# A change to a kernel

A Trainium2 kernel in Tile. Each change is traced through the code before it is run; then its result is given, and at the end why.

## The reference

~~~python
import jax, jax.numpy as jnp
from jax import lax
import numpy as np
D_MODEL = 1024
BATCH = 1
SEQ = 2048
DEPTH = 2
CHUNK = 64
PLE_DIM = 256
N_A = DEPTH // 2
N_B = DEPTH - N_A
POOL_WINDOWS = (2, 4, 8, 16)
N_POOL_GROUPS = len(POOL_WINDOWS)
POOL_GROUP_DIM = D_MODEL // N_POOL_GROUPS
POOL_WMAX = max(POOL_WINDOWS)
SB_HEADS = 16
SB_HEAD_DIM = D_MODEL // SB_HEADS
SB_SCALE = SB_HEAD_DIM ** -0.5
Q_BLOCK = 128
EPS = 1e-6
kernel_name = "yoco_pool_stickbreaking_hybrid"
def rms_norm(x, g):
    xf = x.astype(jnp.float32)
    y = xf * lax.rsqrt(jnp.mean(xf * xf, axis=-1, keepdims=True) + EPS)
    return (y * g.astype(jnp.float32)).astype(x.dtype)
def pool_mixer(h, w_in, w_group, scale, w_out):
    B, S, _ = h.shape
    u, z = jnp.split(h @ w_in, 2, axis=-1)
    u = u.reshape(B, S, N_POOL_GROUPS, POOL_GROUP_DIM)
    uf = u.astype(jnp.float32)
    cs = jnp.cumsum(uf, axis=1)
    cs_ext = jnp.pad(cs, ((0, 0), (POOL_WMAX, 0), (0, 0), (0, 0)))
    pos1 = jnp.arange(1, S + 1)
    means = []
    for g, w in enumerate(POOL_WINDOWS):
        lo = cs_ext[:, POOL_WMAX - w: POOL_WMAX - w + S, g]
        cnt = jnp.minimum(pos1, w).astype(jnp.float32)[None, :, None]
        means.append((cs[:, :, g] - lo) / cnt)
    pooled = (jnp.stack(means, axis=2) - uf).astype(h.dtype)
    mixed = jnp.einsum('bsgc,gcd->bsgd', pooled, w_group).reshape(B, S, D_MODEL) * scale
    return (mixed * jax.nn.silu(z)) @ w_out
def split_heads(t):
    B, S, _ = t.shape
    return t.reshape(B, S, SB_HEADS, SB_HEAD_DIM).transpose(0, 2, 1, 3)
def stick_breaking_attention(q, k, v):
    S = q.shape[2]
    outs = []
    for blk in range(S // Q_BLOCK):
        t0 = blk * Q_BLOCK
        L = t0 + Q_BLOCK
        logits = jnp.einsum('bhtd,bhsd->bhts', q[:, :, t0:L], k[:, :, :L]).astype(jnp.float32) * SB_SCALE
        t_idx = t0 + jnp.arange(Q_BLOCK)[:, None]
        s_idx = jnp.arange(L)[None, :]
        mask = s_idx < t_idx
        log_keep = jnp.where(mask, jax.nn.log_sigmoid(-logits), 0.0)
        later = lax.cumsum(log_keep, axis=log_keep.ndim - 1, reverse=True) - log_keep
        log_a = jax.nn.log_sigmoid(logits) + later
        a = jnp.where(mask, jnp.exp(log_a), 0.0)
        outs.append(jnp.einsum('bhts,bhsd->bhtd', a.astype(v.dtype), v[:, :, :L]))
    return jnp.concatenate(outs, axis=2)
def setup_inputs(seed: int = 0) -> dict:
    key = jax.random.key(seed)
    ks = jax.random.split(key, 20)
    D, C = D_MODEL, POOL_GROUP_DIM
    f32 = jnp.float32
    def nrm(k, shape, fan_in, gain=1.0):
        return jax.random.normal(k, shape, f32) * (gain * fan_in ** -0.5)
    def gain(k, shape):
        return 1.0 + 0.05 * jax.random.normal(k, shape, f32)
    return {
        "x": jax.random.normal(ks[0], (BATCH, SEQ, D), f32),
        "p": jax.random.normal(ks[1], (DEPTH, BATCH, SEQ, PLE_DIM), f32),
        "a_norm": gain(ks[2], (N_A, D)),
        "a_w_in": nrm(ks[3], (N_A, D, 2 * D), D),
        "a_w_group": nrm(ks[4], (N_A, N_POOL_GROUPS, C, C), C),
        "a_scale": gain(ks[5], (N_A, D)),
        "a_w_out": nrm(ks[6], (N_A, D, D), D, 0.5),
        "kv_norm": gain(ks[7], (D,)),
        "w_kv": nrm(ks[8], (D, 2 * D), D),
        "k_norm": gain(ks[9], (SB_HEAD_DIM,)),
        "b_norm": gain(ks[10], (N_B, D)),
        "b_w_in": nrm(ks[11], (N_B, D, 2 * D), D),
        "b_q_norm": gain(ks[12], (N_B, SB_HEAD_DIM)),
        "b_w_out": nrm(ks[13], (N_B, D, D), D, 0.5),
        "ple_w": nrm(ks[14], (DEPTH, PLE_DIM, D), PLE_DIM, 0.5),
        "ple_gate_w": nrm(ks[15], (DEPTH, D, D), D),
    }
def reference(x, p, a_norm, a_w_in, a_w_group, a_scale, a_w_out, kv_norm, w_kv, k_norm,
              b_norm, b_w_in, b_q_norm, b_w_out, ple_w, ple_gate_w):
    B, S, _ = x.shape
    k_sh = v_sh = None
    for i in range(DEPTH):
        if i < N_A:
            h = rms_norm(x, a_norm[i])
            x = x + pool_mixer(h, a_w_in[i], a_w_group[i], a_scale[i], a_w_out[i])
        else:
            j = i - N_A
            if j == 0:
                kv_in = rms_norm(x, kv_norm)
                k_all, v_all = jnp.split(kv_in @ w_kv, 2, axis=-1)
                k_sh = rms_norm(split_heads(k_all), k_norm)
                v_sh = split_heads(v_all)
            h = rms_norm(x, b_norm[j])
            q, z = jnp.split(h @ b_w_in[j], 2, axis=-1)
            q = rms_norm(split_heads(q), b_q_norm[j])
            o = stick_breaking_attention(q, k_sh, v_sh)
            o = o.transpose(0, 2, 1, 3).reshape(B, S, D_MODEL)
            x = x + (o * jax.nn.silu(z)) @ b_w_out[j]
        x = x + (p[i] @ ple_w[i]) * jax.nn.sigmoid(x @ ple_gate_w[i])
    return x
_drawn_inputs = setup_inputs
def setup_inputs(seed=0):
    import zlib
    import numpy as np
    out = dict(_drawn_inputs(seed))
    spreads = {}
    factors = {'a_norm': 3.169,
     'a_scale': 4.426,
     'kv_norm': 6.002,
     'k_norm': 8.0,
     'b_norm': 5.954,
     'b_q_norm': 8.0}
    for name, (base, spread) in spreads.items():
        noise = np.random.default_rng([zlib.crc32(name.encode()), seed]).standard_normal(out[name].shape)
        drawn = base * np.exp(spread * noise) if base else spread * noise
        out[name] = __import__('jax').numpy.asarray(drawn.astype(out[name].dtype))
    for name, factor in factors.items():
        out[name] = (out[name] * factor).astype(out[name].dtype)
    return out
~~~

## The kernel

This version passes the check below. Parts that the changes do not touch are left out, as marked.

~~~python
import itertools
from contextlib import ExitStack
import concourse.bass as bass
import concourse.tile as tile
from concourse import mybir
from concourse._compat import with_exitstack
from concourse.masks import make_identity
F32 = mybir.dt.float32
F32R = mybir.dt.float32r
AF = mybir.ActivationFunctionType
ALU = mybir.AluOpType
AX = mybir.AxisListType
P = 128
D = 1024
S = 2048
KT = D // P
NH = 16
HD = 64
PLE = 256
W5 = 512
NSUB = S // W5
EPS = 1e-6
WIN = (2, 4, 8, 16)
STEPS = 22
HALO = 16
def f(ap):
    return ap.bitcast(F32)
@with_exitstack
def trunk_kernel(ctx, tc, x, xt, pt0, wut, cols, heads, zin, grp, aout, agate, aple,
                 bq, kv, bz, bout, bgate, bple, outt):
    nc = tc.nc
    V, A, G, T = nc.vector, nc.scalar, nc.gpsimd, nc.tensor
    cp = ctx.enter_context(tc.tile_pool(name="cp", bufs=1))
    dram = ctx.enter_context(tc.tile_pool(name="dram", bufs=1, space=bass.MemoryType.DRAM))
    ident = cp.tile([P, P], F32, name="ident")
    make_identity(nc, ident)
    ones = cp.tile([P, 1], F32, name="ones")
    V.memset(ones, 1.0)
    neghalf = cp.tile([P, 8], F32, name="neghalf")
    V.memset(neghalf, -0.5)
    rcnt = cp.tile([P, 4, HALO], F32, name="rcnt")
# ... lines 42 to 45 left out
    g_a = cp.tile([P, KT], F32, name="g_a")
    gains = cp.tile([P, 3 * KT], F32, name="gains")
    g_s, g_b, g_kv = (gains[:, i * KT : (i + 1) * KT] for i in range(3))
    gqk = cp.tile([P, 1], F32, name="gqk")
    r2all = cp.tile([P, NSUB, 4], F32, name="r2all")
    r2s = [r2all[:, s, :] for s in range(NSUB)]
    x2d = [[dram.tile([P, W5], F32, name=f"x2d{s}_{o}") for o in range(KT)] for s in range(NSUB)]
    x2p = [[dram.tile([P, 2, W5], F32, name=f"x2p{s}_{o}") for o in range(KT)] for s in range(NSUB - 1)]
    zd = [[dram.tile([P, W5], F32, name=f"zd{s}_{o}") for o in range(KT)] for s in range(NSUB)]
    qd = [[dram.tile([P, 2, W5], F32, name=f"qd{s}_{m}") for m in range(NH // 2)] for s in range(NSUB)]
    kd = [[dram.tile([P, 2, W5], F32, name=f"kd{s}_{m}") for m in range(NH // 2)] for s in range(NSUB)]
    vd = [[dram.tile([8, P, 4, P], F32, name=f"vd{s}_{b}") for b in range(2)] for s in range(NSUB)]
    ve = [[dram.tile([4, W5], F32, name=f"ve{s}_{b}") for b in range(2)] for s in range(NSUB)]
    wod = [dram.tile([P, 2, 2, 4, P], F32, name=f"wod{o}") for o in range(KT)]
    wgd = [dram.tile([P, 2, 2, 4, P], F32, name=f"wgd{o}") for o in range(KT)]
    wzd = [dram.tile([P, 2, 2, 4, P], F32, name=f"wzd{o}") for o in range(KT)]
    wld = [dram.tile([P, 2, 2, P], F32, name=f"wld{o}") for o in range(KT)]
    def rsqrt_mean(out_ap, ss, n, pool, tag):
        w = ss.shape[-1]
        ms = pool.tile([P, w], F32, tag=tag + "ms", name="ms")
        G.tensor_scalar(out=ms, in0=ss, scalar1=1.0 / n, scalar2=EPS, op0=ALU.mult, op1=ALU.add)
        G.tensor_tensor(out=out_ap, in0=ms, in1=neghalf[:, 0:w], op=ALU.pow)
    state = {"w": 0, "first": True, "raw": 0, "u": 0, "d": 0, "pin": True, "mid": None}
    split_once = {}
    pend = []
    def queue(**io_):
        ins = nc.sync.dma_start(**io_)
        if state["pin"]:
            tc.keep_in_program_order(ins)
        return ins
    def stored_late():
        now, pend[:] = list(pend), []
        for fn in now:
            fn()
    class Weights:
        def __init__(self, src, kts, c0, n, gain=None, kept=None, stay=lambda ins: ins):
            self.src, self.c0, self.n, self.gain, self.kept, self.stay = src, c0, n, gain, kept, stay
            self.kk = min(W5 // n, kts)
            self.units, self.raws = [], {}
            self.k0s = list(range(0, kts, self.kk))
        def part(self, half):
            return self.k0s if len(self.k0s) <= 4 and not half else self.k0s[4 * half : 4 * half + 4]
        def reread(self):
            if (self.kept, self.c0, 0) in split_once and not self.units:
                for k0 in self.part(0):
                    state["u"] += 1
                    self.units.append(wp[state["u"] % 2].tile([P, 2, self.kk, self.n], F32R, tag="wpair", name="wpair"))
                    queue(out=f(self.units[-1]), in_=split_once[self.kept, self.c0, k0])
        def fetch(self, half=0):
            for k0 in self.part(half):
                if (self.kept, self.c0, k0) in split_once:
                    continue
                state["raw"] += 1
                if state["raw"] % 3:
                    raw = io.tile([P, self.kk, self.n], F32, tag="io", name="wraw")
                else:
                    raw = wraw.tile([P, self.kk, self.n], F32, tag="wraw", name="wraw")
                queue(out=raw, in_=self.src[self.c0 // self.n, k0 // self.kk])
                self.raws[k0] = raw
        def convert(self, half=0):
            kk, n, gain, kept, c0 = self.kk, self.n, self.gain, self.kept, self.c0
            self.reread()
            for k0 in self.part(half):
# ... lines 109 to 111 left out
                pr = wp[state["u"] % 2].tile([P, 2, kk, n], F32R, tag="wpair", name="wpair")
# ... lines 113 to 125 left out
                if kept is not None:
                    d = split_once[kept, c0, k0] = dram.tile([P, 2, kk, n], F32, name=f"{kept}_{c0}_{k0}")
                    pend.append(lambda d=d, pr=pr: queue(out=d, in_=f(pr)))
    def wst(units, kt, hl, c0, n=P):
        kk = units[0].shape[2]
        return units[kt // kk][:, hl, kt % kk, c0 : c0 + n]
    def product(pss_, units, acts, c0s, order=None, beside=(), begin=True, end=True):
        beside = iter(beside)
        order = order or range(len(acts))
        for kt in order:
# ... lines 136 to 148 left out
    io = ctx.enter_context(tc.tile_pool(name="io", bufs=10))
    act = ctx.enter_context(tc.tile_pool(name="act", bufs=18))
    wboth = ctx.enter_context(tc.tile_pool(name="wboth", bufs=6))
    psboth = ctx.enter_context(tc.tile_pool(name="psboth", bufs=2, space=bass.MemoryType.PSUM))
    def pair(nm):
        return act.tile([P, 2, W5], F32R, tag="act", name=nm)
    def load_q(c, h):
        qa = io.tile([P, W5], F32R, tag="io", name="qa")
        qb = io.tile([P, W5], F32R, tag="io", name="qb")
        rows = qd[c][h // 2][h % 2 * HD : (h % 2 + 1) * HD]
        for l in range(2):
            nc.sync.dma_start(out=f(qa)[l * HD : (l + 1) * HD], in_=rows[:, l])
            nc.sync.dma_start(out=f(qb)[(1 - l) * HD : (2 - l) * HD], in_=rows[:, l])
        return qa, qb
    def load_k(kc, h):
        kk = io.tile([P, W5], F32R, tag="io", name="kk")
        rows = kd[kc][h // 2][h % 2 * HD : (h % 2 + 1) * HD]
        for l in range(2):
            nc.sync.dma_start(out=f(kk)[l * HD : (l + 1) * HD], in_=rows[:, l])
        return kk
    def load_v(kc, h):
        vv = io.tile([P, 4, P], F32R, tag="io", name="vv")
        nc.sync.dma_start(out=f(vv), in_=vd[kc][h // 8][h % 8])
        return vv
    def stored(src):
        units = []
        for u in [src[:, 0], src[:, 1]] if len(src.shape) == 5 else [src]:
            pr = wboth.tile([P, 2, u.shape[2], P], F32R, tag="wpair", name="wpair")
            nc.sync.dma_start(out=f(pr), in_=u)
            units.append(pr)
        return units
    early = {"v": [], "s": []}
    with ExitStack() as st:
        wraw = st.enter_context(tc.tile_pool(name="wraw", bufs=3))
        wpair = st.enter_context(tc.tile_pool(name="wpair", bufs=6))
        wp = (wpair, wboth)
        t2 = st.enter_context(tc.tile_pool(name="t2", bufs=2))
        psd = st.enter_context(tc.tile_pool(name="psd", bufs=4, space=bass.MemoryType.PSUM))
        pst = st.enter_context(tc.tile_pool(name="pst", bufs=2, space=bass.MemoryType.PSUM))
        def dense():
            state["d"] += 1
            return (psd if state["d"] % 3 else psboth).tile([P, W5], F32, tag="psd", name="psd")
        def turned():
            return pst.tile([P, 4, P], F32, tag="pst", name="pst")
        def tmp(nm):
            return t2.tile([P, W5], F32, tag="tmp", name=nm, bufs=8)
        hp = st.enter_context(tc.tile_pool(name="hp", bufs=1))
        halo = [[hp.tile([P, HALO], F32, name=f"halo{o}_{i}") for i in range(2)] for o in range(KT)]
        for o in range(KT):
            V.memset(halo[o][0], 0.0)
        def bcast(r, nm, rb=None):
            ps = turned()
            for j in range(4):
                ins = T.transpose(ps[:, j, :], r[:, j : j + 1].to_broadcast([P, P]), ident)
                if j == 0:
                    tc.keep_in_program_order(ins)
            if rb is None:
                rb = t2.tile([P, W5], F32, tag="rb", name="rb" + nm, bufs=1)
            A.copy(out=rb, in_=ps.rearrange("q j t -> q (j t)"))
            return rb
        def split(pr, src, lo):
            A.copy(out=pr[:, 0], in_=src)
            lo.tensor_tensor(out=pr[:, 1], in0=src, in1=f(pr[:, 0]), op=ALU.subtract)
        lag = []
        late = []
        def settle():
            while late:
                late.pop(0)()
        chunk = [{"zs": {}, "m": {}, "fold": {}} for _ in range(NSUB)]
        def load_x(s, q):
            xs = chunk[s].setdefault("xs", [])
            for o in (2 * q, 2 * q + 1):
                xin = io.tile([P, W5], F32, tag="io", name="xin")
                where = dict(out=xin, in_=xt[o * P : (o + 1) * P, s * W5 : (s + 1) * W5])
                if s or o:
                    queue(**where)
                else:
                    tc.keep_in_program_order(nc.scalar.dma_start(**where))
                xs.append(xin)
        def load_tokens(s, q):
            xn = pair("xn") if s else t2.tile([P, 2, W5], F32R, tag="t4", name="xn", bufs=4)
            xn = f(xn).rearrange("q e n -> q (e n)")
            t0 = s * W5 + q * P
            queue(out=xn, in_=x[0, t0 : t0 + P, :])
            chunk[s].setdefault("xn", []).append(xn)
        def prep(s):
            stay = (lambda ins: ins) if s else tc.keep_in_program_order
            xs, col = chunk[s]["xs"], chunk[s].setdefault("x", [])
            parts = t2.tile([P, 4], F32, tag="parts", name="parts")
            def squares(q):
                xn = chunk[s]["xn"][q]
                stay(A.activation(out=xn, in_=xn, func=AF.Square, accum_out=parts[:, q : q + 1]))
            def norm():
                r = t2.tile([P, 4], F32, tag="rx", name="rx")
                rsqrt_mean(r, parts, D, t2, "x")
                chunk[s]["r"] = r
            def all_squares():
                for q in range(4):
                    squares(q)
                    if q == 3:
                        norm()
                    yield
            if not s:
                chunk[0]["squares"] = all_squares()
            for o in range(KT):
                low = (lambda: None) if s else first_weights(o)
                pr = pair("xp")
                stay(A.copy(out=pr[:, 0], in_=xs[o]))
# ... lines 257 to 265 left out
        def load_first(g):
            wz0["c0"] = D + g * 256
            tc.keep_in_program_order(nc.scalar.dma_start(out=g_a, in_=cols[:, 0:KT]))
            for q in range(4):
                raw = (wraw if q < 3 else io).tile([P, 2, 256], F32, tag="wraw" if q < 3 else "io", name="wraw")
                queue(out=raw, in_=zin[4 + g, q])
                wz0["raw"].append(raw)
                load_x(0, q)
                if not q:
                    wz0["gs"] = load_gains()
        def first_weights(o):
            q, j = o // 2, o % 2
            raw, ga = wz0["raw"][q], g_a[:, o : o + 1]
            if not j:
                state["u"] += 1
                wz0["pair"].append(wp[state["u"] % 2].tile([P, 2, 2, 256], F32R, tag="wpair", name="wpair"))
# ... lines 282 to 284 left out
            def low():
                tc.keep_in_program_order(
                    V.scalar_tensor_tensor(out=pr[:, 1, j], in0=raw[:, j], scalar=ga, in1=f(pr[:, 0, j]),
                                           op0=ALU.mult, op1=ALU.subtract))
            def store():
                d = split_once["wi", wz0["c0"], 2 * q] = dram.tile([P, 2, 2, 256], F32, name=f"wz0_{q}")
                queue(out=d, in_=f(pr))
            if j:
                late.append(store)
            return low
        def first_beside():
            raws, wg = chunk[0]["fold"].pop(3)
            lead, folded = prep(0), fold(3, raws, wg)
            next(lead)
            next(lead)
            def behind():
                for kt in range(KT):
                    next(lead, None)
                    if kt == 4:
                        maps[3].convert()
                        wg.extend(maps[3].units)
                    if kt > 2:
                        next(folded, None)
                    if kt == 7:
                        maps[2].convert()
                    yield
                yield from folded
            return behind()
        def load_fold(g):
            raws = []
            wg = []
            for ct in range(2):
                raw = f(pair("uraw")).rearrange("q e n -> q (e n)")
                c0 = g * 256 + ct * P
                queue(out=raw, in_=wut[c0 : c0 + P, :])
                raws.append(raw)
            if g < 3:
                maps[g] = Weights(grp[g], 2, 0, 256, stay=tc.keep_in_program_order)
                maps[g].fetch()
            return raws, wg
        def fold(g, raws, wg):
            units = chunk[0].setdefault("wu", {})[g] = []
            wts = []
            stay = tc.keep_in_program_order
            def across(i):
                wt = pair("wt")
                src = raws[i % 2][:, i // 2 * W5 : (i // 2 + 1) * W5]
                stay(A.copy(out=wt[:, 0], in_=src))
                stay(V.tensor_tensor(out=wt[:, 1], in0=src, in1=f(wt[:, 0]), op=ALU.subtract))
                wts.append(wt)
            def mapped(i):
# ... lines 336 to 345 left out
                pr = wp[state["u"] % 2].tile([P, 2, 2, 256], F32R, tag="wpair", name="wpair")
# ... lines 347 to 352 left out
                d = split_once["wi", g * 256, 2 * i] = dram.tile([P, 2, 2, 256], F32, name=f"wu_{g}_{i}")
                pend.append(lambda: queue(out=d, in_=f(pr)))
            for i in range(4):
                across(i)
# ... lines 357 to 362 left out
        def turning(g):
            chunk[0]["fold"][g] = folded = fold(g, *chunk[0]["fold"][g])
            for kt in range(KT):
                if kt == 2:
                    maps[g].convert()
                if 2 < kt < 7:
                    next(folded)
                yield
        def second_beside(g):
            folded = chunk[0]["fold"].pop(g)
            if g == 2:
                folded = fold(g, *folded)
            for kt in range(KT):
                if g == 2 or kt > 3:
                    next(folded, None)
                if g == 2:
                    next(chunk[0]["squares"], None)
                yield
        def run_z(s, g, wz):
            ck = chunk[s]
            beside = ()
            if not s and g == 3:
                beside = first_beside()
                wz = wz0["pair"]
            elif not s and g:
                beside = turning(g - 1)
            pss2 = [dense(), dense()]
            product(pss2, wz, ck["x"], (0, P), range(KT), beside)
            settle()
            if not s and g == 3:
                ck["z3"] = pss2
                return
            if "rb" not in ck:
                ck["rb"] = bcast(ck["r"], "x")
            gate_of(ck, g, pss2)
        def gate_of(ck, g, pss2):
            zs = []
            for k in range(2):
                zr, sg = tmp("zr"), tmp("sg")
                V.tensor_tensor(out=zr, in0=pss2[k], in1=ck["rb"], op=ALU.mult)
                A.activation(out=sg, in_=zr, func=AF.Sigmoid)
                G.tensor_tensor(out=zr, in0=zr, in1=sg, op=ALU.mult)
                zs.append(zr)
            ck["zs"][g] = zs
        def run_u(s, g, wu):
            ck, win = chunk[s], WIN[g]
            pss2 = [dense(), dense()]
            product(pss2, wu or ck["wu"].pop(g), ck["x"], (0, P), None, second_beside(g - 1) if g and not s else ())
            if "z3" in ck:
                ck["rb"] = bcast(ck["r"], "x")
                gate_of(ck, g, ck.pop("z3"))
            for k in range(2):
                o = 2 * g + k
                ub = t2.tile([P, HALO + W5], F32, tag="ub", name="ub", bufs=2)
# ... lines 417 to 420 left out
                while sh < win:
                    nx = t2.tile([P, HALO + W5], F32, tag="us", name="us", bufs=2)
# ... lines 423 to 429 left out
                if s == 0:
                    t0 = t2.tile([P, HALO], F32, tag="t0", name="t0", bufs=1)
# ... lines 432 to 438 left out
                else:
                    split(pr, po, V)
        def whole(prs, nm):
            ts = []
            for pr in prs:
                ts.append(tmp(nm))
                G.tensor_tensor(out=ts[-1], in0=f(pr[:, 0]), in1=f(pr[:, 1]), op=ALU.add)
            return ts
        def run_o(s, b, wo):
            ck = chunk[s]
            ts = whole(ck["x"][2 * b : 2 * b + 2], "ta")
            pss2 = [dense(), dense()]
            if b < 2:
                product(pss2, wo, ck["m"], (0, P), [6, 7, 4, 5, 2, 3], end=False)
                if not b:
                    ck["o"] = pss2, wo, ts
                    return
                for (pss2, wo, ts), b in ((ck.pop("o"), 0), ((pss2, wo, ts), 1)):
                    product(pss2, wo, ck["m"], (0, P), [0, 1], begin=False)
                    residual(s, ts, pss2)
# ... lines 459 to 461 left out
        def residual(s, ts, pss2):
            ck = chunk[s]
            for t, ps in zip(ts, pss2):
                V.tensor_tensor(out=t, in0=ps, in1=t, op=ALU.add)
            for t in ts:
                pr = pair("x1")
                split(pr, t, V)
                ck.setdefault("x1", []).append(pr)
        def load_p(s):
            col = []
            for k in range(2):
                pin = io.tile([P, W5], F32, tag="io", name="pin")
                queue(out=pin, in_=pt0[0, k * P : (k + 1) * P, s * W5 : (s + 1) * W5])
                pr = pair("ple")
                split(pr, pin, V)
                col.append(pr)
            chunk[s]["p"] = col
        def run_g(s, b, wg, wl):
            ck = chunk[s]
            if b == 0:
                load_p(s)
            ts = whole(ck["x1"][2 * b : 2 * b + 2], "tx2")
            pss2, pls = [dense(), dense()], [dense(), dense()]
            product(pss2, wg, ck["x1"], (0, P))
# ... lines 486 to 492 left out
            for k in range(2):
                o, t = 2 * b + k, ts[k]
                pend.append(lambda s=s, o=o, t=t: queue(out=x2d[s][o], in_=t))
                pr = pair("x2")
                split(pr, t, V)
                ck.setdefault("x2", []).append(pr)
            for k in range(2):
                o, t = 2 * b + k, ts[k]
                sq = tmp("sq")
                A.activation(out=sq, in_=t, func=AF.Square)
                if o:
                    na = t2.tile([P, W5], F32, tag="acc", name="acc")
                    G.tensor_tensor(out=na, in0=ck["acc"], in1=sq, op=ALU.add)
                    sq = na
                ck["acc"] = sq
        def scaled(s, n):
            ck = chunk[s]
            if n == 0:
                ck["rb2"] = bcast(ck["r2"], "2")
            for o, t in ck.pop("whole", ()):
                V.tensor_tensor(out=t, in0=t, in1=ck["rb2"], op=ALU.mult)
                pr = t2.tile([P, 2, W5], F32R, tag="t4", name="xz", bufs=4)
                split(pr, t, V)
                pend.append(lambda o=o, pr=pr: queue(out=x2p[s][o], in_=f(pr)))
            for o in range(2 * n, min(2 * n + 2, KT)):
                t = t2.tile([P, HALO + W5], F32, tag="us", name="xw", bufs=2)[:, 0:W5]
                queue(out=t, in_=x2d[s][o])
                ck.setdefault("whole", []).append((o, t))
        def run_kvq(s, kind, b, ws):
            ck = chunk[s]
            for j0 in (0, 2):
                if j0 and state["mid"]:
                    state.pop("mid")()
                    state["mid"] = None
                pss2 = [dense(), dense()]
                for kt in range(KT):
                    for i in range(2):
                        tk = slice((j0 + i) * P, (j0 + i + 1) * P)
                        for xh, wh in ((0, 0), (1, 0), (0, 1)):
                            T.matmul(pss2[i], ck["x2"][kt][:, xh, tk], wst(ws, kt, wh, 0, W5),
                                     start=(kt == 0 and xh == 0 and wh == 0), stop=(kt == KT - 1 and wh == 1))
                    if kt == 2:
                        stored_late()
                    while j0 == 0 and kt == KT - 1 and lag:
                        lag.pop(0)()
                    if kind != "q" and kt == 4 and s + 1 < NSUB:
                        next(ck["nxt"], None)
                if "r2" not in ck:
                    ps = turned()
                    for j in range(4):
                        T.matmul(ps[:, 0, j : j + 1], ck["acc"][:, j * P : (j + 1) * P], ones,
                                 start=True, stop=True)
                    ss = t2.tile([P, 4], F32, tag="ssx", name="ss2")
                    A.copy(out=ss, in_=ps[:, 0, 0:4])
                    rsqrt_mean(r2s[s], ss, D, t2, "x")
                    ck["r2"] = r2s[s]
                fins = [token_major(s, kind, b, j0 + i, pss2[i]) for i in range(2)]
                if kind == "v":
                    settle()
                    (early["v"] if s == NSUB - 1 and b else late).extend(fins)
                else:
                    for fin in fins:
                        fin()
                if s + 1 < NSUB:
                    n = 4 * "qkv".index(kind) + 2 * b + j0 // 2 - 1
                    if 0 <= n <= KT // 2:
                        scaled(s, n)
                quarter = {("q", 1): 0, ("k", 0): 1, ("k", 1): 2, ("v", 0): 3}.get((kind, b))
                if quarter is not None and j0 == 0 and s + 1 < NSUB:
                    load_x(s + 1, quarter)
                    load_tokens(s + 1, quarter)
                    if "nxt" not in ck:
                        ck["nxt"] = prep(s + 1)
            if kind == "v" and b == 1 and s + 1 < NSUB:
                for _ in ck["nxt"]:
                    pass
        def token_major(s, kind, b, j, ps):
            tk = slice(j * P, (j + 1) * P)
            rj = chunk[s]["r2"][:, j : j + 1]
            ps8 = ps.rearrange("q (h d) -> q h d", d=HD)
            if kind == "v":
# ... lines 574 to 576 left out
                else:
                    vr = t2.tile([P, 8, HD], F32, tag="tmp", name="vr", bufs=8)
                    vs = t2.tile([P, 8, HD], F32, tag="qn", name="vs", bufs=5)
                A.activation(out=vr, in_=ps8, func=AF.Identity, scale=rj)
                last = s == NSUB - 1 and b
                start = nc.sync.dma_start if last else nc.scalar.dma_start
                prev, chunk[s]["vr"] = chunk[s].get("vr"), vr
                start(out=ve[s][b][j : j + 1], in_=vr.rearrange("q h d -> q (h d)")[P - 1 : P])
                def shifted(stay=lambda ins: ins):
                    for lo, hi in ((0, 112), (112, P - 1)):
                        stay(start(out=vs[lo + 1 : hi + 1], in_=vr[lo:hi]))
                    if j:
                        stay(start(out=vs[0:1], in_=prev[P - 1 : P]))
                    elif s:
                        stay(start(out=vs[0:1].rearrange("q h d -> q (h d)"), in_=ve[s - 1][b][3:4]))
                    else:
                        V.memset(vs[0:1], 0.0)
# ... lines 594 to 597 left out
                return lambda: differences(s, b, j, vr, vs)
            return keyed(s, kind, b, j, ps8, rj)
        def differences(s, b, j, vr, vs):
            if s == NSUB - 1 and b:
                stay = tc.keep_in_program_order
                vv = pair("vv").rearrange("q e (g n) -> q (e g) n", n=2 * HD).rearrange("q h (e d) -> q h e d", d=HD)
            else:
                stay = lambda ins: ins
                vv = t2.tile([P, 8, 2, HD], F32R, tag="t4", name="vv", bufs=4)
            stay(G.tensor_tensor(out=vs, in0=vs, in1=vr, op=ALU.subtract))
            stay(A.copy(out=vv[:, :, 0, :], in_=vs))
            stay(V.tensor_tensor(out=vv[:, :, 1, :], in0=vs, in1=f(vv[:, :, 0, :]), op=ALU.subtract))
            stay(queue(
                out=vd[s][b][:, :, j, :].rearrange("h q n -> q h n"), in_=f(vv).rearrange("q h e d -> q h (e d)")))
        def keyed(s, kind, b, j, ps8, rj):
            qs = t2.tile([P, 8, HD], F32, tag="tmp", name="qs", bufs=8)
            A.activation(out=qs, in_=ps8, func=AF.Identity, scale=rj)
            sq = t2.tile([P, 8, HD], F32, tag="tmp", name="sqq", bufs=8)
            A.activation(out=sq, in_=qs, func=AF.Square)
            ss = t2.tile([P, 8], F32, tag="ssq", name="ssq")
            V.tensor_reduce(out=ss, in_=sq, op=ALU.add, axis=AX.X)
            rq = t2.tile([P, 8], F32, tag="rq", name="rq")
            rsqrt_mean(rq, ss, HD, t2, "q")
            return lambda: normed(s, kind, b, j, qs, rq)
        def normed(s, kind, b, j, qs, rq):
            qn = t2.tile([P, 8, HD], F32, tag="qn", name="qn", bufs=5)
            tc.keep_in_program_order(
                V.tensor_tensor(out=qn, in0=qs, in1=rq.unsqueeze(2).to_broadcast([P, 8, HD]), op=ALU.mult))
            rows = chunk[s].setdefault((kind, b), [])
            rows.append(qn)
            if j < 3:
                return
            def finish(m):
# ... lines 631 to 636 left out
                hl = t2.tile([P, 2, W5], F32R, tag="t4", name="hl", bufs=4)
                if kind == "k":
                    split(hl, pt, V)
                else:
                    A.activation(out=hl[:, 0], in_=pt, func=AF.Identity, scale=gqk)
                    V.scalar_tensor_tensor(out=hl[:, 1], in0=pt, scalar=gqk, in1=f(hl[:, 0]),
                                           op0=ALU.mult, op1=ALU.subtract)
                queue(out=(kd if kind == "k" else qd)[s][4 * b + m], in_=f(hl))
            for m in range(4):
                lag.append(lambda m=m: finish(m))
        def load_gains():
            nc.scalar.dma_start(out=gains, in_=cols[:, KT:])
            gs = t2.tile([P, 2], F32, tag="gs", name="gs", bufs=1)
            nc.scalar.dma_start(out=gs, in_=heads)
            return gs
        def join_gains(gs):
            V.scalar_tensor_tensor(out=gqk, in0=gs[:, 1:2], scalar=HD ** -0.5, in1=gs[:, 0:1],
                                   op0=ALU.mult, op1=ALU.mult)
        steps = []
        for s in range(NSUB):
            for g in (3, 2, 1, 0):
                def load(g=g, s=s, z=0):
                    if not s and not z:
                        return (None,)
                    return (Weights(zin, KT, z * D + g * 256, 256, g_a, "wi"),)
                steps.append((lambda load=load: load(z=1), lambda *w, s=s, g=g: run_z(s, g, *w)))
# ... lines 663 to 666 left out
            for b in range(4):
                steps.append((lambda b=b: (Weights(agate, KT, b * 256, 256),
                                           Weights(aple, 2, b * 256, 256)),
                              lambda *w, s=s, b=b: run_g(s, b, *w)))
            for kind, wsrc, base, gain in (("q", bq, 0, g_b), ("k", kv, 0, g_kv), ("v", kv, D, g_kv)):
                for b in range(2):
                    def load(wsrc=wsrc, base=base, b=b, gain=gain, s=s, kind=kind):
                        return (Weights(wsrc, KT, base + b * W5, W5, gain),)
                    steps.append((load, lambda *w, s=s, kind=kind, b=b: run_kvq(s, kind, b, *w)))
        def keep(src, kts, k0, o, dst, gain=None):
            raw = io.tile([P, kts, P], F32, tag="io", name="kraw")
            queue(out=raw, in_=src[o, k0 // kts])
            def parted():
                pr = t2.tile([P, 2, kts, P], F32R, tag="t4", name="kpair", bufs=4)
                if gain is None:
                    split(pr, raw, G)
                else:
                    for j in range(kts):
                        g = gain[:, k0 + j : k0 + j + 1]
                        A.activation(out=pr[:, 0, j], in_=raw[:, j], func=AF.Identity, scale=g)
                        V.scalar_tensor_tensor(out=pr[:, 1, j], in0=raw[:, j], scalar=g, in1=f(pr[:, 0, j]),
                                               op0=ALU.mult, op1=ALU.subtract)
                pend.append(lambda: queue(out=dst, in_=f(pr)))
            waiting.append(parted)
        waiting = []
# ... lines 692 to 704 left out
        warm = t2.tile([P, 1], F32, tag="warm", name="warm", bufs=1)
# ... lines 706 to 710 left out
        def feed(i, act_, half=0):
            for w in fed[i] if i < len(steps) else ():
                if w and w.part(half):
                    getattr(w, act_)(half)
        for i, (_, run) in enumerate(steps):
# ... lines 716 to 723 left out
            if wide:
                feed(i + 1, "fetch", 1)
                def mid(i=i):
                    feed(i + 1, "convert", 1)
                    feed(i + 2, "fetch")
                state["mid"] = mid
            elif not i:
                feed(2, "fetch")
                for q in range(4):
# ... lines 733 to 746 left out
            if (8 if s else 10) <= step < (20 if s + 1 < NSUB else 16):
                kept.pop(0)()
                if s + 1 < NSUB and 12 <= step < (16 if s else 18):
                    kept.pop(0)()
            run(*[w and w.units for w in fed[i]])
        assert not kept
        settle()
        stored_late()
        state["pin"] = False
    with ExitStack() as st:
        kap = st.enter_context(tc.tile_pool(name="kap", bufs=1))
        ppool = st.enter_context(tc.tile_pool(name="ppool", bufs=12))
        t2 = st.enter_context(tc.tile_pool(name="s2", bufs=2))
        psa = st.enter_context(tc.tile_pool(name="psa", bufs=2, space=bass.MemoryType.PSUM))
        pso = st.enter_context(tc.tile_pool(name="pso", bufs=2, space=bass.MemoryType.PSUM))
        psl = st.enter_context(tc.tile_pool(name="psl", bufs=2, space=bass.MemoryType.PSUM))
        NK = 4
        kaps = [kap.tile([P, W5], F32, name=f"kap{i}") for i in range(NK)]
        zeros = kap.tile([P, 1], F32, name="zeros")
        V.memset(zeros, 0.0)
        ahead = kap.tile([P, W5], F32, name="ahead")
# ... lines 768 to 772 left out
        def soon(k, fn):
            if tail[0]:
                fn()
                return lambda: None
            item = (now[0] + k, len(due), fn)
            due.append(item)
            def force():
                if item in due:
                    due.remove(item)
                    fn()
            return force
        def settle(n=None):
            while due and (n is None or min(due, key=lambda d: d[0])[0] <= n):
                item = min(due, key=lambda d: d[0])
                due.remove(item)
                item[2]()
        def stay(ins):
            return ins if tail[0] else tc.keep_in_program_order(ins)
        def load_ends(c):
            raw = t2.tile([8, W5], F32, tag="tmp", name="ends", bufs=4)
            for b in range(2):
                nc.sync.dma_start(out=raw[4 * b : 4 * b + 4], in_=ve[c][b])
            def turned():
                pt = psa.tile([P, 4, 8], F32, tag="psa", name="psae")
                for m in range(4):
                    T.transpose(pt[:, m, :], raw[:, m * P : (m + 1) * P], ident[0:8, 0:8])
                en = t2.tile([P, NH // 2, 4], F32, tag="en", name="en")
                A.copy(out=en.rearrange("q (b m) j -> q m b j", b=2), in_=pt.rearrange("q m (b j) -> q m b j", b=2))
                ends[c] = en
            return turned
        def front(st, j):
            w = (j + 1) * P if st["diag"] else W5
            r0 = W5 - w
            ps = psl.tile([P, W5], F32, tag="psl", name="psl")
# ... lines 807 to 813 left out
            def scan():
                pp = ppool.tile([P, W5], F32, tag="pp", name="pp")
                if st["diag"]:
                    V.tensor_tensor_scan(out=pp[:, r0:][:, ::-1], data0=kp[:, r0:][:, ::-1],
                                         data1=ahead[:, r0:][:, ::-1], initial=1.0, op0=ALU.mult, op1=ALU.max)
                else:
                    V.tensor_tensor_scan(out=pp[:, ::-1], data0=kp[:, ::-1], data1=zeros.to_broadcast([P, W5]),
                                         initial=st["carry"][j], op0=ALU.mult, op1=ALU.add)
                st["carry"][j] = pp[:, r0 : r0 + 1]
                st["a"].append((pp, r0))
            return scan
        def turn(st, kt):
            j0 = kt if st["diag"] else 0
            pt = psa.tile([P, W5], F32, tag="psa", name="psa")
            for j in range(j0, 4):
                pp, r0 = st["a"][j]
                T.transpose(pt[:, j * P : (j + 1) * P], pp[:, r0 + kt * P : r0 + (kt + 1) * P], ident)
            at = t2.tile([P, 2, W5], F32R, tag="at", name="at", bufs=3)
            cs = slice(j0 * P, W5)
            A.copy(out=at[:, 0, cs], in_=pt[:, cs])
            V.tensor_tensor(out=at[:, 1, cs], in0=pt[:, cs], in1=f(at[:, 0, cs]), op=ALU.subtract)
            st["at"][kt] = at
        def gather(st, kt):
            cs = slice((kt if st["diag"] else 0) * P, W5)
            if st["diag"] and kt == 0:
                st["o"].append(pso.tile([P, W5], F32, tag="pso", name="pso"))
            po, at, vv = st["o"][0], st["at"].pop(kt), st["v"]
            T.matmul(po[:, cs], vv[:, kt, :], at[:, 0, cs], start=(st["diag"] and kt == 0), stop=False)
            T.matmul(po[:, cs], vv[:, kt, :], at[:, 1, cs], start=False, stop=(st["last"] and kt == 3))
            if st["last"] and kt == 3:
                half, os, ob, c, h2 = st["h"] % 2, st["os"], st["ob"], st["c"], st["h"] // 2
                mine, other = slice(half * HD, (half + 1) * HD), slice((1 - half) * HD, (2 - half) * HD)
                def gated():
                    zt = t2.tile([P, W5], F32, tag="zt", name="zt", bufs=1)
                    nc.sync.dma_start(out=zt, in_=zd[c][h2])
                    for j in range(4):
                        js = slice(j * P, (j + 1) * P)
                        stay(A.activation(out=os[:, js], in_=os[:, js], func=AF.Identity,
                                          bias=ends[c][:, h2, j : j + 1]))
                    G.tensor_tensor(out=os, in0=os, in1=zt, op=ALU.mult)
# ... lines 854 to 859 left out
        def dense():
            if tail[0] and tail[0] % 4:
                tail[0] += 1
                return psl.tile([P, W5], F32, tag="psl", name="psdt")
            if tail[0]:
                tail[0] += 1
            return psboth.tile([P, W5], F32, tag="psd", name="psd")
        def piecewise(ps, units, acts, c0):
            n = len(acts)
            for kt in range(n):
                T.matmul(ps, wst(units, kt, 0, c0), acts[kt][:, 0], start=(kt == 0), stop=False)
                yield
                T.matmul(ps, wst(units, kt, 0, c0), acts[kt][:, 1], start=False, stop=False)
                yield
                T.matmul(ps, wst(units, kt, 1, c0), acts[kt][:, 0], start=False, stop=(kt == n - 1))
                yield
        def pair_up(c):
            if len(ogs[c]) < len(outs[c]):
                os = outs[c][len(ogs[c])]
                pr = pair("og")
                stay(A.copy(out=pr[:, 0], in_=os))
                soon(1, lambda: (V if tail[0] else G).tensor_tensor(
                    out=pr[:, 1], in0=os, in1=f(pr[:, 0]), op=ALU.subtract))
                ogs[c].append(pr)
        def gate_z(c):
# ... lines 885 to 889 left out
            if c == NSUB - 1:
                ps = (psl if "w" in early else psa).tile([P, 4, P], F32, tag="psl" if "w" in early else "psa", name="psar")
                for j in range(4):
                    T.transpose(ps[:, j, :], r2s[c][:, j : j + 1].to_broadcast([P, P]), ident)
                rb = kap.tile([P, W5], F32, tag="rb", name="rb")
                A.copy(out=rb, in_=ps.rearrange("q j t -> q (j t)"))
            for o in range(KT):
# ... lines 897 to 899 left out
                zr = t2.tile([P, W5], F32, tag="tmp", name="zr", bufs=4)
                if c == NSUB - 1:
                    V.tensor_tensor(out=zr, in0=ps, in1=rb, op=ALU.mult)
                def silu(o=o, zr=zr, ps=ps):
                    sg = t2.tile([P, W5], F32, tag="tmp", name="sgz", bufs=4)
                    if c < NSUB - 1:
                        stay(A.copy(out=zr, in_=ps))
                        stay(A.activation(out=sg, in_=ps, func=AF.Sigmoid))
                    else:
                        stay(A.activation(out=sg, in_=zr, func=AF.Sigmoid))
                    G.tensor_tensor(out=zr, in0=zr, in1=sg, op=ALU.mult)
                    nc.sync.dma_start(out=zd[c][o], in_=zr)
# ... lines 912 to 914 left out
        POSTZ = 8 * 24
        HELD = 3 * 24
        POST = 8 * 24 + 8 * 31 + 2
        def post(c):
            pin = t2.tile([P, 2, W5], F32, tag="pin", name="pin", bufs=1)
# ... lines 920 to 924 left out
            for o in range(KT):
                wo = stored(wod[o])
                xr = t2.tile([P, W5], F32, tag="tmp", name="xr", bufs=4)
# ... lines 928 to 932 left out
                def halves(pr=pr, xr=xr):
                    stay(A.copy(out=pr[:, 0], in_=xr))
                    G.tensor_tensor(out=pr[:, 1], in0=xr, in1=f(pr[:, 0]), op=ALU.subtract)
# ... lines 936 to 938 left out
            for k in range(2):
                pr = t2.tile([P, 2, W5], F32R, tag="ple", name="ple")
# ... lines 941 to 946 left out
            for o in range(KT):
# ... lines 948 to 951 left out
                sg = t2.tile([P, W5], F32, tag="tmp", name="sg", bufs=4)
# ... lines 953 to 959 left out
                def finish(o=o, sg=sg, summed=summed):
                    summed()
                    nc.sync.dma_start(out=outt[o * P : (o + 1) * P, c * W5 : (c + 1) * W5], in_=sg)
# ... lines 963 to 971 left out
        def beside(c):
            if c == NSUB - 1:
                for cz in range(c, 0, -1):
                    yield from gate_z(cz)
                for _ in range(POSTZ - HELD):
                    next(last_z)
                    yield
                return
            if c == NSUB - 2:
                yield from last_z
            yield from post(c + 1)
        def widths(n, lag):
            i, j = divmod(n - lag, 4)
            if not 0 <= i < len(slots):
                return 0
            c, _, kc = slots[i]
            return (4 if kc < c else (j + 1 if not lag else 4 - j)) * P
        def shares(n0, n1, total):
            scan, turned_, gathered = ([widths(n, lag) for n in range(n0, n1)] for lag in (0, LAG_T, LAG_G))
            vector = [(0.15 + 0.0022 * a if a else 0.0) + (0.14 + 0.00105 * t if t else 0.0) for a, t in zip(scan, turned_)]
            tensor = [2 * max(0.109, 0.2265 * a / W5) * (a > 0) + 0.109 * t / P + 2 * max(0.109, 0.2265 * g / W5) * (g > 0)
                      for a, t, g in zip(scan, turned_, gathered)]
            part = lambda k: [max(0.5, (k * v - t) / 0.2265) + (AHEAD if n0 + i < LAG_T else 0)
                              for i, (v, t) in enumerate(zip(vector, tensor))]
            lo, hi = 0.0, 20.0
            for _ in range(60):
                mid = (lo + hi) / 2
                lo, hi = (mid, hi) if sum(part(mid)) < total else (lo, mid)
            return dict(zip(range(n0, n1), part(hi)))
# ... lines 1001 to 1008 left out
        LAG_T, LAG_G = 6, 8
        AHEAD = 4
# ... lines 1011 to 1016 left out
        def begin(i):
            c, h, kc = slots[i]
            if kc == c:
                if h == 1:
                    early["ends"] = load_ends(c)
                os = head["os"] if h % 2 else t2.tile([P, W5], F32, tag="os", name="os", bufs=9)
                ob = head["ob"] if h % 2 else t2.tile([P, W5], F32, tag="ob", name="ob", bufs=1)
                head.clear()
                head.update(q=early.pop("q", None) or load_q(c, h), carry=[None] * 4, o=[], os=os, ob=ob)
            kk = early["k"].pop(0) if early["k"] else load_k(kc, h)
            active[i] = dict(head, c=c, h=h, k=kk, v=load_v(kc, h), diag=kc == c, last=kc == 0, a=[], at={})
# ... lines 1028 to 1074 left out
def kernel(**inputs):
# ... lines 1076 to 1080 left out
    def columns(v):
        return _np.asarray(v).reshape(-1, P).T
    def packed(w, n, k):
        w = _np.asarray(w)
        kk = w.shape[0] // P // k
        return w.reshape(kk, k, P, -1, n).transpose(3, 0, 2, 1, 4)
    given = {n: _np.asarray(v) for n, v in inputs.items()}
    laid = {
# ... lines 1089 to 1094 left out
        "heads": _np.stack([_np.tile(given["k_norm"], 2), _np.tile(given["b_q_norm"][0], 2)], axis=1),
# ... lines 1096 to 1109 left out
    for name, v in laid.items():
        a = _np.ascontiguousarray(v)
        arrays[f"in_{name}_dram"] = a
        args.append(nc.dram_tensor(f"in_{name}_dram", a.shape, _mybir.dt.from_np(a.dtype), kind="ExternalInput").ap())
    args.append(nc.dram_tensor("out_0_dram", (D, S), F32, kind="ExternalOutput").ap())
# ... lines 1115 to 1119 left out
~~~

## The check

Each version is built for the chip and then run in the instruction-level simulator with its race detector on. The run must end, and the outputs must be finite and agree with the reference within bounds. A version can fail by a data race, a semaphore race, a deadlock, NaN or inf, wrong values, a read of memory that it has not written, or a refusal by the build. The simulator fills memory that was never written with NaN and refuses most reads of bytes that still belong to an earlier tile. Tile gives a tile its slot at its first write; tiles of one tag take their slots in the order in which the code first writes them, while other ready work may be reordered; a deadlock over slots is found when the kernel is built. The race detector takes semaphore waits and drains, with what follows from them, as order. Queue order serves between TensorE's matmuls and transposes, except in the row-tile case below; on another engine it does not order a compute instruction's write after an earlier compute instruction's read, whatever the distance. It also counts as data races, when nothing orders them, two engines on one PSUM bank and 32-partition quadrant, reads included; two matmuls from different row tiles of one tiling mode into one bank and quadrant; and two Pool instructions in which different Q7 cores both read or both write the same 16 partitions, the cores being counted from each operand's start partition. A wait on an engine's compute instruction covers its earlier compute instructions. Most reads of SBUF or PSUM bytes last written under another tensor's name are refused, padding included.

## Change 1, to the kernel above

~~~diff
--- before.py
+++ after.py
@@ -507,17 +507,18 @@
                 ck["acc"] = sq
         def scaled(s, n):
             ck = chunk[s]
-            if n == 0:
-                ck["rb2"] = bcast(ck["r2"], "2")
-            for o, t in ck.pop("whole", ()):
+            if n < 0:
+                ck["rb2"], ck["whole"] = bcast(ck["r2"], "2"), []
+            else:
+                o, t = ck["whole"].pop(0)
                 V.tensor_tensor(out=t, in0=t, in1=ck["rb2"], op=ALU.mult)
                 pr = t2.tile([P, 2, W5], F32R, tag="t4", name="xz", bufs=4)
                 split(pr, t, V)
                 pend.append(lambda o=o, pr=pr: queue(out=x2p[s][o], in_=f(pr)))
-            for o in range(2 * n, min(2 * n + 2, KT)):
+            for o in (0, 1) if n < 0 else range(n + 2, min(n + 3, KT)):
                 t = t2.tile([P, HALO + W5], F32, tag="us", name="xw", bufs=2)[:, 0:W5]
                 queue(out=t, in_=x2d[s][o])
-                ck.setdefault("whole", []).append((o, t))
+                ck["whole"].append((o, t))
         def run_kvq(s, kind, b, ws):
             ck = chunk[s]
             for j0 in (0, 2):
@@ -533,6 +534,11 @@
                                      start=(kt == 0 and xh == 0 and wh == 0), stop=(kt == KT - 1 and wh == 1))
                     if kt == 2:
                         stored_late()
+                    turn = {(0, 3): 0, (2, 1): 1, (2, 4): 2}.get((j0, kt))
+                    if turn is not None and s + 1 < NSUB and kind != "v":
+                        n = 3 * (2 * "qk".index(kind) + b - 1) + turn
+                        if -1 <= n < KT:
+                            scaled(s, n)
                     while j0 == 0 and kt == KT - 1 and lag:
                         lag.pop(0)()
                     if kind != "q" and kt == 4 and s + 1 < NSUB:
@@ -553,10 +559,6 @@
                 else:
                     for fin in fins:
                         fin()
-                if s + 1 < NSUB:
-                    n = 4 * "qkv".index(kind) + 2 * b + j0 // 2 - 1
-                    if 0 <= n <= KT // 2:
-                        scaled(s, n)
                 quarter = {("q", 1): 0, ("k", 0): 1, ("k", 1): 2, ("v", 0): 3}.get((kind, b))
                 if quarter is not None and j0 == 0 and s + 1 < NSUB:
                     load_x(s + 1, quarter)
~~~

### Trace

**1. The diff in order.**
- `scaled`, first branch: `n < 0` now does the `bcast` (pool tag `pst`, tag `rb`) and sets `ck["whole"] = []`. Any other `n` pops one `(o, t)` from the list, where the old code took all of them.
- `scaled`, load loop: `(0, 1)` for `n < 0`, otherwise `range(n + 2, min(n + 3, KT))`. It writes tag `us` (2 slots) from `x2d[s][o]`.
- `run_kvq`, inside the `kt` loop: calls `scaled` at `(j0, kt)` = (0,3), (2,1), (2,4), for kinds q and k and `s + 1 < NSUB`. It touches tag `t4` (4 slots), `us`, `pend`, the SP queue and V/A/T.
- `run_kvq`, after `fins`: the old call is removed.

**2. Index arithmetic.** `n = 3 * (2 * "qk".index(kind) + b - 1) + turn`.
- q,b=0 gives -3, -2, -1, and only -1 passes `-1 <= n < KT`.
- q,b=1 gives 0, 1, 2; k,b=0 gives 3, 4, 5; k,b=1 gives 6, 7, 8, and 8 is dropped.
- For kind v, `"qk".index` would raise, but `kind != "v"` stands before it in the `and`.

Calls therefore run n = -1, 0, ..., 7, once each and in order.

**3. Loads against pops.** n=-1 loads o=0,1. n=0 pops 0 and loads `range(2,3)` = 2. n=3 pops 3 and loads 5. n=5 pops 5 and loads 7. n=6 has `range(8,8)` and n=7 has `range(9,8)`, both empty. That makes eight loads and eight pops, and the list is never empty at a pop. Each of the eight `x2p[s][o]` gets one store. The lambda binds `o=o, pr=pr`, so the later rebinding of `o` in the load loop does not reach it.

**4. Is `ck["r2"]` there at n=-1?** That call is at q, b=0, j0=2, kt=4. `if "r2" not in ck:` runs after the j0=0 half of the same step and sets it. At (0,3) of that step n is -3, so nothing reads it earlier. Closed by that line.

**5. Is `x2d` written before it is read?** The last `run_g` appends stores of o=6,7 to `pend`. `if kt == 2: stored_late()` in q,b=0, j0=0 issues what is left. The reads start at j0=2, kt=4. They name the same DRAM tiles, so the dependency is recorded and a completion wait follows. The Trainium skill page on DMA says that queue placement alone orders nothing and a semaphore wait is needed; the tracked tile access supplies it.

**6. Does the broadcast in the middle of an accumulation spoil sums?** `bcast` transposes into `turned()`, [P,4,P] fp32 = 2 KiB, a full bank of its own. The open group lies in two `dense()` tiles, each a different bank. The skill page on PSUM confines the clearing of written-bits to the output's bank, so the bits of `pss2` stay. The pinned transpose waits on `rsqrt_mean`, which waits on `A.copy(out=ss...)` and the four small matmuls, all traced earlier. No TensorE instruction behind it feeds them. The evacuating `A.copy` touches only the `pst` bank.

**7. Tag `rb`, one slot.** `rb2` now lives until n=7, at k,b=1, j0=2, kt=1; it formerly ended in k,b=0. The other taker is `bcast(ck["r"], "x")`, called in `run_z` of the next chunk, after all six kvq steps (the call in `run_u` is reached only in chunk 0). The `bcast` calls printed are only these three, and the previous `rb` was last read by `run_u`. No overlap.

**8. Tag `us`, two slots.** n=-1 fills both. At n=0 tile 0 is multiplied in place, split, then tile 2 is loaded into the freed slot. The pinned DMA waits on the V multiply and both halves of `split`. Those wait on tile 0's load, which is ahead on SP, and on a `t4` slot. So the `us` question becomes a `t4` question. The next other user of `us` is `run_u` of the following chunk.

**9. Tag `t4`: can a pinned SP instruction wait on a store behind it?** This is the real novelty. At q,b=1, j0=0: kt=2 flushes `pend`; kt=3 (n=0) creates xz0, whose store goes to `pend`. At kt=7 `lag` runs four `finish`, each with an `hl` in `t4` and an immediate pinned `queue(...)`. The store of xz0 is issued only at j0=2, kt=2. Formerly every `xz` was flushed before `lag` ran.

If slots went strictly round, the order xz0, hl0, hl1, hl2, hl3 would make hl3 need xz0's slot. Its pinned store stands before xz0's store on SP, which would be a cycle. The allocator instead takes any slot from a free pool when the first write comes. hl0 releases its slot once its store is done, and that store is ahead of hl3's. xz0 holds one slot and three serve the four `hl`. The chunk 0 code fits this too: `xp` tiles stay live until `run_o`, while `uraw`, `wt` and the mixer pairs pass more than 18 further `act` tiles through 18 slots.

**10. Continuing that step.** At j0=2, kt=1 (n=1) xz1 takes a slot: xz0 and xz1 are held, and all `hl` stores are earlier on SP. The load of o=3 follows and needs xz1 written, which holds. kt=2 stores both. kt=4 (n=2) makes xz2, one pended tile carried into the next step. The same pattern recurs in k,b=0 with n=3,4,5 and k,b=1 with n=6,7; the last store goes out at j0=2, kt=2.

**11. `kpair` beside them.** `parted` also takes `t4` and pends its store. Where `waiting` is drained is in left-out lines. `run_kvq` and `mid` are printed whole and do not drain it, so it falls in the step loop outside those bodies. At most two `keep` per step are seen (`12 <= step < (16 if s else 18)`). With xz2 carried over that is three tiles before the flush at kt=2, one fewer than two old `xz` plus two `kpair`. Even two more `kpair` between the halves would make four with xz0 and xz1. The exact drain point remains unseen.

**12. `hl` and PSUM.** `finish` needs `pst` slots that are freed when `hl` is written. `hl` needs its slot and that xz0 has been first written. xz0 depends on `rb2` and a load already issued, not on a later matmul. The body of `finish` is partly left out; its printed reads are of `pt`.

**13. Kind v.** At v,b=0 no `xz` is pended, since n=7 was flushed in k,b=1. `differences` uses `t4` with an immediate queue, unhindered. Lag from k,b=1 runs at v,b=0, kt=7 with no xz held.

**14. Operands and removed block.** V multiplies SBUF by SBUF and `split` is as before, all from partition 0. No new shape or pool appears. The removed block carried no waits of its own, and its work is covered by steps 2 and 3. Values are the same products `x2 * rb2`.

**15. Weighing.** No fault was found. The riskiest access is hl3's first write while xz0's store is still pended behind it on pinned SP; it is closed by free-pool slots and the immediate `queue(out=(kd if kind == "k" else qd)...)` of hl0. What stays open is the unseen drain of `waiting`, which the count suggests is no tighter than before. The forecast is a pass.

Verdict before the run: it passes the check (chance of passing: 86 in 100).

### Result

The version passed the check.

## Why change 1 passed

A near version produced NaN or inf:

~~~text
NonfiniteError: x2p2_0_152 has 131072 nan elements, 100%
~~~

From that version to this one:

~~~diff
--- before.py
+++ after.py
@@ -515,5 +515,5 @@
                 pr = t2.tile([P, 2, W5], F32R, tag="t4", name="xz", bufs=4)
                 split(pr, t, V)
-                pend.append(lambda: queue(out=x2p[s][o], in_=f(pr)))
+                pend.append(lambda o=o, pr=pr: queue(out=x2p[s][o], in_=f(pr)))
             for o in (0, 1) if n < 0 else range(n + 2, min(n + 3, KT)):
                 t = t2.tile([P, HALO + W5], F32, tag="us", name="xw", bufs=2)[:, 0:W5]
~~~

The easiest break is in `scaled`. The store is deferred through `pend`, while the same call goes on to `for o in (0, 1) if n < 0 else range(n + 2, min(n + 3, KT))`, which rebinds `o`. A Python closure reads a variable when it is called, not when it is made. This rule comes from the language, not from the chip.

The near version used `lambda: queue(out=x2p[s][o], in_=f(pr))`. For n = 0 to 5 the load loop leaves `o` at n + 2, so tiles 0 to 5 go to `x2p[s][2]` to `x2p[s][7]`. For n = 6 and 7 the loop is empty and `o` stays 6 and 7. Nothing writes `x2p[s][0]` or `x2p[s][1]`. The message fits: `x2p2_0_152` is chunk 2, tile 0, and its 131072 NaN elements are 128 x 2 x 512, the whole tile.

With `lambda o=o, pr=pr:` the popped index is fixed at creation, so the eight stores reach eight tiles.

The slot order also held. At kt = 7, up to one `xz` waits in `pend` beside the four `hl` tiles over four `t4` slots; each `hl` is stored at once by its own `queue`, so a slot comes free. The build found no deadlock.

The trace in hindsight. Step 3 decided it: it noted that the lambda "binds `o=o, pr=pr`, so the later rebinding of `o` in the load loop does not reach it", which is what the near version's failure shows. Its eight loads and eight pops recount correctly, as do n = -1 to 7 in step 2.



Step 9 rested on the free-pool allocation of `t4` slots and step 11 on the unseen drain of `waiting`; step 12 met left-out lines of `finish`. The clean build and run settle those doubts for this version. Step 15 ranked the `t4` order as riskiest, whereas the near version broke at the binding that step 3 had closed.

To carry over. When a deferred lambda is made before a loop in the same function that reuses its variable name, check that the value is bound as a default argument. List the target index of every deferred store and see that each tile read later is among them.
